# Broadcasting head 0's cumulative gate row on the tensor engine, and re-placing the k-pairs that use the seven-product scheme in both feed-forward matmuls

A Trainium2 kernel in Tile, reviewed for correctness before it was run.

## The reference

~~~python
import jax
import jax.numpy as jnp
from jax import lax
import numpy as np
D_MODEL = 2048
BATCH = 1
SEQ = 256
DEPTH = 1
CHUNK = 64
SUB_CHUNK = 16
CONV_WIDTH = 4
GDN_HEAD_DIM = 128
GDN_HEADS = D_MODEL // (2 * GDN_HEAD_DIM)
GDN_WIDTH = GDN_HEADS * GDN_HEAD_DIM
HGRN_HEAD_DIM = 128
HGRN_VALUE_DIM = 128
HGRN_HEADS = D_MODEL // (2 * HGRN_VALUE_DIM)
HGRN_WIDTH = HGRN_HEADS * HGRN_HEAD_DIM
HGRN_V_WIDTH = HGRN_HEADS * HGRN_VALUE_DIM
D_MIX = GDN_WIDTH + HGRN_V_WIDTH
IN_PROJ_WIDTH = 4 * GDN_WIDTH + 2 * GDN_HEADS + 2 * HGRN_WIDTH + 2 * HGRN_V_WIDTH
D_FF = 4 * D_MODEL
NORM_EPS = 1e-6
L2_EPS = 1e-6
kernel_name = 'hybrid_gdn_hgrn2_block'
def rms_norm(x, w):
    xf = x.astype(jnp.float32)
    y = xf * lax.rsqrt(jnp.mean(xf * xf, axis=-1, keepdims=True) + NORM_EPS)
    return (y * w.astype(jnp.float32)).astype(x.dtype)
def head_rms_norm(o, w):
    return o * lax.rsqrt(jnp.mean(o * o, axis=-1, keepdims=True) + NORM_EPS) * w.astype(jnp.float32)
def l2_normalize(t):
    return t * lax.rsqrt(jnp.sum(t * t, axis=-1, keepdims=True) + L2_EPS)
def to_heads(t, n_heads):
    b, s, _ = t.shape
    return t.reshape(b, s, n_heads, -1).transpose(0, 2, 1, 3).astype(jnp.float32)
def from_heads(t):
    b, h, s, d = t.shape
    return t.transpose(0, 2, 1, 3).reshape(b, s, h * d)
def causal_depthwise_conv(t, w):
    return lax.conv_general_dilated(
        t, w[:, None, :].astype(t.dtype), window_strides=(1,),
        padding=[(w.shape[0] - 1, 0)], dimension_numbers=('NWC', 'WIO', 'NWC'),
        feature_group_count=t.shape[-1])
def gated_delta_rule_chunked(q, k, v, beta, g):
    b_, h_, t_, dk = q.shape
    dv = v.shape[-1]
    n_chunks = t_ // CHUNK
    q, k, v, beta, g = (t.reshape(b_, h_, n_chunks, CHUNK, *t.shape[3:]) for t in (q, k, v, beta, g))
    G = jnp.cumsum(g, axis=-1)
    pos = jnp.arange(CHUNK)
    incl = pos[:, None] >= pos[None, :]
    strict = pos[:, None] > pos[None, :]
    decay = jnp.exp(jnp.where(incl, G[..., :, None] - G[..., None, :], -jnp.inf))
    kk = jnp.einsum('bhncd,bhnsd->bhncs', k, k)
    unit_lower = jnp.where(strict, beta[..., :, None] * kk * decay, 0.0) + jnp.eye(CHUNK, dtype=jnp.float32)
    rhs = beta[..., None] * jnp.concatenate([v, jnp.exp(G)[..., None] * k], axis=-1)
    sol = lax.linalg.triangular_solve(unit_lower, rhs, left_side=True, lower=True, unit_diagonal=True)
    u_v, w = sol[..., :dv], sol[..., dv:]
    attn = jnp.einsum('bhncd,bhnsd->bhncs', q, k) * decay
    q_g = q * jnp.exp(G)[..., None]
    g_last = G[..., -1:]
    k_end = k * jnp.exp(g_last - G)[..., None]
    state_decay = jnp.exp(G[..., -1])
    def step(S, xs):
        u_v_c, w_c, q_c, attn_c, k_c, sd_c = xs
        u = u_v_c - jnp.einsum('bhcd,bhde->bhce', w_c, S)
        o = jnp.einsum('bhcd,bhde->bhce', q_c, S) + jnp.einsum('bhcs,bhse->bhce', attn_c, u)
        S = S * sd_c[..., None, None] + jnp.einsum('bhcd,bhce->bhde', k_c, u)
        return S, o
    xs = tuple(jnp.moveaxis(t, 2, 0) for t in (u_v, w, q_g, attn, k_end, state_decay))
    s0 = jnp.zeros((b_, h_, dk, dv), jnp.float32)
    _, o = lax.scan(step, s0, xs)
    return jnp.moveaxis(o, 0, 2).reshape(b_, h_, t_, dv)
def hgrn2_chunked(q, k, v, log_f):
    b_, h_, t_, dk = q.shape
    dv = v.shape[-1]
    n_chunks = t_ // CHUNK
    n_sub = CHUNK // SUB_CHUNK
    b_cum = jnp.cumsum(log_f.reshape(b_, h_, n_chunks, CHUNK, dk), axis=3)
    def blocks(t):
        return jnp.moveaxis(t.reshape(b_, h_, n_chunks, n_sub, SUB_CHUNK, t.shape[-1]), 2, 0)
    sub = jnp.arange(SUB_CHUNK)
    diag_mask = (sub[:, None] >= sub[None, :])[:, :, None]
    blk = jnp.arange(n_sub)
    off_mask = (blk[:, None] > blk[None, :])[:, :, None]
    def step(S, xs):
        qc, kc, vc, bc = xs
        b_end = bc[..., -1, :]
        b_start = jnp.concatenate([jnp.zeros_like(b_end[..., :1, :]), b_end[..., :-1, :]], axis=-2)
        o_inter = jnp.einsum('bhsid,bhde->bhsie', qc * jnp.exp(bc), S)
        d_diag = jnp.exp(jnp.where(diag_mask, bc[..., :, None, :] - bc[..., None, :, :], -jnp.inf))
        a_diag = jnp.einsum('bhsid,bhsijd,bhsjd->bhsij', qc, d_diag, kc)
        q_rel = qc * jnp.exp(bc - b_start[..., None, :])
        k_rel = kc * jnp.exp(b_end[..., None, :] - bc)
        d_off = jnp.exp(jnp.where(off_mask, b_start[..., :, None, :] - b_end[..., None, :, :], -jnp.inf))
        a_off = jnp.einsum('bhxid,bhxyd,bhyjd->bhxyij', q_rel, d_off, k_rel)
        o = (o_inter + jnp.einsum('bhsij,bhsje->bhsie', a_diag, vc)
             + jnp.einsum('bhxyij,bhyje->bhxie', a_off, vc))
        b_last = b_end[..., -1, :]
        k_state = kc * jnp.exp(b_last[:, :, None, None, :] - bc)
        S = S * jnp.exp(b_last)[..., None] + jnp.einsum('bhsjd,bhsje->bhde', k_state, vc)
        return S, o
    xs = (blocks(q), blocks(k), blocks(v), blocks(b_cum))
    s0 = jnp.zeros((b_, h_, dk, dv), jnp.float32)
    _, o = lax.scan(step, s0, xs)
    return jnp.moveaxis(o, 0, 2).reshape(b_, h_, t_, dv)
def gated_deltanet_group(qkv, z, a, b, conv_w, a_log, dt_bias, norm_w):
    qkv = jax.nn.silu(causal_depthwise_conv(qkv, conv_w))
    q, k, v = jnp.split(qkv, 3, axis=-1)
    q = l2_normalize(to_heads(q, GDN_HEADS)) * (GDN_HEAD_DIM ** -0.5)
    k = l2_normalize(to_heads(k, GDN_HEADS))
    v = to_heads(v, GDN_HEADS)
    beta = jax.nn.sigmoid(b.astype(jnp.float32)).transpose(0, 2, 1)
    g = (-jnp.exp(a_log.astype(jnp.float32))
         * jax.nn.softplus(a.astype(jnp.float32) + dt_bias.astype(jnp.float32))).transpose(0, 2, 1)
    o = gated_delta_rule_chunked(q, k, v, beta, g)
    o = head_rms_norm(o, norm_w) * jax.nn.silu(to_heads(z, GDN_HEADS))
    return from_heads(o)
def hgrn2_group(q, f, i, g, lower_bound, norm_w):
    lb = lower_bound.reshape(HGRN_HEADS, 1, HGRN_HEAD_DIM)
    f_logit = to_heads(f, HGRN_HEADS)
    forget = lb + (1.0 - lb) * jax.nn.sigmoid(f_logit)
    key = (1.0 - lb) * jax.nn.sigmoid(-f_logit)
    o = hgrn2_chunked(jax.nn.silu(to_heads(q, HGRN_HEADS)), key, to_heads(i, HGRN_HEADS), jnp.log(forget))
    o = head_rms_norm(o, norm_w) * jax.nn.silu(to_heads(g, HGRN_HEADS))
    return from_heads(o)
def hybrid_token_mixer(n, w_in, conv_w, a_log, dt_bias, gdn_norm_w, lower_bound, hgrn_norm_w, w_out):
    proj = n @ w_in
    o1 = 3 * GDN_WIDTH
    o2 = o1 + GDN_WIDTH
    o3 = o2 + GDN_HEADS
    o4 = o3 + GDN_HEADS
    o5 = o4 + HGRN_WIDTH
    o6 = o5 + HGRN_WIDTH
    o7 = o6 + HGRN_V_WIDTH
    qkv_a, z_a, a_a, b_a, q_b, f_b, i_b, g_b = jnp.split(proj, [o1, o2, o3, o4, o5, o6, o7], axis=-1)
    y_a = gated_deltanet_group(qkv_a, z_a, a_a, b_a, conv_w, a_log, dt_bias, gdn_norm_w)
    y_b = hgrn2_group(q_b, f_b, i_b, g_b, lower_bound, hgrn_norm_w)
    y = jnp.concatenate([y_a, y_b], axis=-1).astype(n.dtype)
    return y @ w_out
def squared_relu_mlp(n, w1, w2):
    return jnp.square(jax.nn.relu(n @ w1)) @ w2
def setup_inputs(seed: int = 0) -> dict:
    key = jax.random.key(seed)
    ks = jax.random.split(key, 16)
    f32 = jnp.float32
    x = jax.random.normal(ks[0], (BATCH, SEQ, D_MODEL), f32)
    w_in = jax.random.normal(ks[1], (DEPTH, D_MODEL, IN_PROJ_WIDTH), f32) * D_MODEL ** -0.5
    conv_w = jax.random.normal(ks[2], (DEPTH, CONV_WIDTH, 3 * GDN_WIDTH), f32) * CONV_WIDTH ** -0.5
    gdn_a_log = jnp.log(jax.random.uniform(ks[3], (DEPTH, GDN_HEADS), f32, 1.0, 16.0))
    dt = jnp.exp(jax.random.uniform(ks[4], (DEPTH, GDN_HEADS), f32, np.log(1e-3), np.log(1e-1)))
    gdn_dt_bias = dt + jnp.log(-jnp.expm1(-dt))
    gdn_norm_w = 1.0 + 0.02 * jax.random.normal(ks[5], (DEPTH, GDN_HEAD_DIM), f32)
    hgrn_lb_logits = 0.1 * jax.random.normal(ks[6], (DEPTH + 1, HGRN_WIDTH), f32)
    hgrn_norm_w = 1.0 + 0.02 * jax.random.normal(ks[7], (DEPTH, HGRN_VALUE_DIM), f32)
    w_out = jax.random.normal(ks[8], (DEPTH, D_MIX, D_MODEL), f32) * D_MIX ** -0.5
    norm_mix_w = 1.0 + 0.02 * jax.random.normal(ks[9], (DEPTH, D_MODEL), f32)
    norm_ffn_w = 1.0 + 0.02 * jax.random.normal(ks[10], (DEPTH, D_MODEL), f32)
    w_ff1 = jax.random.normal(ks[11], (DEPTH, D_MODEL, D_FF), f32) * D_MODEL ** -0.5
    w_ff2 = jax.random.normal(ks[12], (DEPTH, D_FF, D_MODEL), f32) * D_FF ** -0.5
    norm_final_w = 1.0 + 0.02 * jax.random.normal(ks[13], (D_MODEL,), f32)
    return {'x': x, 'w_in': w_in, 'conv_w': conv_w, 'gdn_a_log': gdn_a_log,
            'gdn_dt_bias': gdn_dt_bias, 'gdn_norm_w': gdn_norm_w, 'hgrn_lb_logits': hgrn_lb_logits,
            'hgrn_norm_w': hgrn_norm_w, 'w_out': w_out, 'norm_mix_w': norm_mix_w,
            'norm_ffn_w': norm_ffn_w, 'w_ff1': w_ff1, 'w_ff2': w_ff2, 'norm_final_w': norm_final_w}
def reference(x, w_in, conv_w, gdn_a_log, gdn_dt_bias, gdn_norm_w, hgrn_lb_logits, hgrn_norm_w,
              w_out, norm_mix_w, norm_ffn_w, w_ff1, w_ff2, norm_final_w):
    lower_bounds = jnp.cumsum(jax.nn.softmax(hgrn_lb_logits.astype(jnp.float32), axis=0), axis=0)
    h = x
    for layer in range(DEPTH):
        n = rms_norm(h, norm_mix_w[layer])
        h = h + hybrid_token_mixer(n, w_in[layer], conv_w[layer], gdn_a_log[layer], gdn_dt_bias[layer],
                                   gdn_norm_w[layer], lower_bounds[layer], hgrn_norm_w[layer], w_out[layer])
        n = rms_norm(h, norm_ffn_w[layer])
        h = h + squared_relu_mlp(n, w_ff1[layer], w_ff2[layer])
    return rms_norm(h, norm_final_w)
_drawn_inputs = setup_inputs
def setup_inputs(seed=0):
    import zlib
    import numpy as np
    out = dict(_drawn_inputs(seed))
    spreads = {}
    factors = {'gdn_norm_w': 20.925,
     'hgrn_lb_logits': 8.0,
     'hgrn_norm_w': 22.84,
     'norm_mix_w': 3.188,
     'norm_ffn_w': 12.027,
     'norm_final_w': 7.697}
    for name, (base, spread) in spreads.items():
        noise = np.random.default_rng([zlib.crc32(name.encode()), seed]).standard_normal(out[name].shape)
        drawn = base * np.exp(spread * noise) if base else spread * noise
        out[name] = jnp.asarray(drawn.astype(out[name].dtype))
    for name, factor in factors.items():
        out[name] = (out[name] * factor).astype(out[name].dtype)
    return out
~~~

## The kernel before

This version passed the check below.

Parts that the change does not touch are left out, as marked.

~~~python
from contextlib import ExitStack
import concourse.bass as bass
import concourse.tile as tile
from concourse import mybir
from concourse._compat import with_exitstack
F32 = mybir.dt.float32
F32R = mybir.dt.float32r
AF = mybir.ActivationFunctionType
ALU = mybir.AluOpType
AX = mybir.AxisListType
PSUM = bass.MemoryType.PSUM
DRAM = bass.MemoryType.DRAM
P = 128
T = 256
D = 2048
KT = D // P
DFF = 8192
NH = 8
CH = 64
EPS = 1e-6
NKEEP = 130
LEVELS = (32, 16, 8, 4, 2)
NL = len(LEVELS)
NM = NL + 1
_CONST_COLS = {}
def _constants():
# ... lines 27 to 36 left out
    for n, m in enumerate(LEVELS[1:] + (1,)):
        hm[:, n if m > 1 else NM - 1] = (a // (2 * m) == b // (2 * m)) & (a % (2 * m) < m) & (b % (2 * m) >= m)
    hm[:, NM - 2] = a == b
    parts = {
# ... lines 41 to 43 left out
        "ones": np.ones((P, P)),
        "upper": same & (i <= j),
        "m0": m0,
        "m1": m1,
# ... lines 48 to 56 left out
    for name, v in parts.items():
        _CONST_COLS[name] = (at, at + v.shape[1])
        at += v.shape[1]
        cols.append(np.asarray(v, np.float32))
    return np.ascontiguousarray(np.concatenate(cols, 1))
RB, UB, MXB = 2, 1, 2
SOLVE_AT, INVERT_AT = 3, 7
@with_exitstack
def hybrid_block(ctx: ExitStack, tc: tile.TileContext, x, xt, w_in, w_ab, params, w_out, w_ff1, w_ff2,
                 norm_final_w, consts, out):
    nc = tc.nc
    PE, ACT, DVE, POOL, SP = nc.tensor, nc.scalar, nc.vector, nc.gpsimd, nc.sync
# ... lines 69 to 71 left out
    cpool = ctx.enter_context(tc.tile_pool(name="cpool", bufs=1))
    wpool = ctx.enter_context(tc.tile_pool(name="wpool", bufs=4))
    spool = ctx.enter_context(tc.tile_pool(name="spool", bufs=3))
    bpool = ctx.enter_context(tc.tile_pool(name="bpool", bufs=1))
    dpool = ctx.enter_context(tc.tile_pool(name="dpool", bufs=1, space=DRAM))
    yctx = ExitStack()
    hpool = yctx.enter_context(tc.tile_pool(name="hpool", bufs=1))
    ypool = yctx.enter_context(tc.tile_pool(name="ypool", bufs=1))
    NYA = 12
    yTa = ypool.tile([P, NYA, 2 * T], F32R, tag="yT", name="yTa")
    mctx = ExitStack()
    mp = mctx.enter_context(tc.tile_pool(name="mp", bufs=1))
    psP = mctx.enter_context(tc.tile_pool(name="psP", bufs=2, space=PSUM))
    psM = mctx.enter_context(tc.tile_pool(name="psM", bufs=MXB, space=PSUM))
    def wtile():
        return wpool.tile([P, 2048], F32, tag="w", name="w")
    def acc_p(tag):
        return psP.tile([P, 512], F32, tag=tag, name="acc")
    def mx(name):
        return psM.tile([P, 512], F32, tag="mx", name=name)
    def sv(name):
        return psM.tile([P, 512], F32, tag="sv", name=name, bufs=4 - MXB)
    last_lo = [None]
    def split(w, n, hi=None, lo=None, pieces=1, eng=DVE):
        if hi is None:
            hi = spool.tile([P, n], F32R, tag="hi", name="hi")
            lo = spool.tile([P, n], F32R, tag="lo", name="lo")
        if pieces == 1:
            ACT.copy(hi, w)
            last_lo[0] = eng.tensor_tensor(out=lo, in0=w, in1=hi.bitcast(F32), op=ALU.subtract)
        else:
            for i in range(pieces):
                s = slice(i * n // pieces, (i + 1) * n // pieces)
                split(w[:, s], None, hi[:, s], lo[:, s], eng=eng)
        return hi, lo
    big = hpool.tile([P, 2 * D], F32, tag="h", name="big")
    x3 = big.rearrange("p (k t) -> p k t", k=KT)
    cst = cpool.tile([P, NKEEP], F32, tag="cst", name="cst")
    cst_a = mp.tile([P, consts.shape[1] - NKEEP], F32, tag="cst", name="cst_a")
    prm = cpool.tile([P, NPARAM], F32, tag="prm", name="prm")
    w_first = [wtile() for _ in range(2)]
    ACT.dma_start(prm, params)
    def load(eng, dst, src, pieces):
        for a, b in pieces:
            eng.append((dst[:, a:b], src[:, a:b]))
    xs, ws = [], []
    load(xs, x3, xt, [(2 * n, 2 * n + 2) for n in range(8)])
# ... lines 119 to 123 left out
    wab = mp.tile([P, KT, 16], F32, tag="Xt", name="wab")
    def C(name):
        a, b = _CONST_COLS[name]
        return cst[:, a:b] if b <= NKEEP else cst_a[:, a - NKEEP:b - NKEEP]
    ident, ones = C("ident"), C("ones")
    eps = C("eps")
    cols, cw = prm[:, 0:50], prm[:, 50:146]
    hp = prm[:, 146:162].rearrange("p (a h) -> p a h", a=2)
    xT = bpool.tile([P, KT, 2 * T], F32R, tag="xT", name="xT")
    rB = cpool.tile([P, T], F32, tag="rB", name="rB")
    junk = mp.tile([P, 1024], F32, tag="big", name="junk")
    sums = mp.tile([P, 1024], F32, tag="u", name="sums")
# ... lines 136 to 139 left out
    warm = mx("warm")
    POOL.memset(sums[:, 0:P], 0.0)
    for _ in range(11):
        PE.matmul(warm[:, 0:P], lhsT=sums[:, 0:P], rhs=sums[:, 0:P], start=True, stop=True)
    for k in range(KT):
        to_T(xT, k, x3[:, k, :], cols[:, k:k + 1])
    ones_r = cpool.tile([P, P], F32R, tag="ones_r", name="ones_r")
    def squares(c, after):
        t = junk if c else sums
        DVE.tensor_copy(t[:, 0:1], after)
        ACT.activation(t, big[:, c * 1024:(c + 1) * 1024], AF.Square)
# ... lines 151 to 155 left out
    gnw = cpool.tile([P, 4], F32, tag="gnw", name="gnw")
# ... lines 157 to 169 left out
    par = cpool.tile([P, 6, NH], F32, tag="par", name="par")
# ... lines 171 to 174 left out
        ACT.activation(u, u, AF.Ln, bias=1.0)
    def parameters():
        l0, l1 = cols[:, 34:42], cols[:, 42:50]
        DVE.tensor_tensor(out=par[:, 2, :], in0=l0, in1=l1, op=ALU.max)
        DVE.tensor_tensor(out=par[:, 3, :], in0=l0, in1=par[:, 2, :], op=ALU.subtract)
        DVE.tensor_tensor(out=par[:, 4, :], in0=l1, in1=par[:, 2, :], op=ALU.subtract)
        ACT.activation(par[:, 3:5, :], par[:, 3:5, :], AF.Exp)
        DVE.tensor_tensor(out=par[:, 5, :], in0=par[:, 3, :], in1=par[:, 4, :], op=ALU.add)
        DVE.reciprocal(par[:, 5, :], par[:, 5, :])
        DVE.tensor_tensor(out=lb, in0=par[:, 3, :], in1=par[:, 5, :], op=ALU.mult)
        DVE.tensor_scalar(oml, lb, -1.0, 1.0, ALU.mult, ALU.add)
        DVE.tensor_scalar(gnw[:, 0:1], cols[:, 32:33], float(P) ** -0.5, None, ALU.mult)
        DVE.tensor_copy(gnw[:, 1:2], cols[:, 33:34])
    gate = cpool.tile([P, 2, 16], F32, tag="gate", name="gate")
    nsc = cpool.tile([P, 6, NH], F32, tag="nsc", name="nsc")
    def gates():
        ab = spool.tile([P, KT, 2, 16], F32R, tag="hi", name="ab")
        split(wab, None, ab[:, :, 0, :], ab[:, :, 1, :])
        pab = mx("pab")
        for k in range(KT):
            PE.matmul(pab[0:32, :], lhsT=ab[:, k].rearrange("p s c -> p (s c)"), rhs=xT[:, k, :],
                      start=(k == 0), stop=(k == KT - 1))
        abt = mp.tile([32, 2 * T], F32, tag="uz", name="abt")
        DVE.tensor_tensor(out=abt.rearrange("p (a t) -> p a t", a=2), in0=pab[0:32, :].rearrange("p (a t) -> p a t", a=2),
                          in1=rB[0:32, :].unsqueeze(1).to_broadcast([32, 2, T]), op=ALU.mult)
        pg = mx("pg")
        for hf in range(2):
            for part in range(2):
                c = part * T + hf * P
                PE.matmul(pg[:, hf * 16:(hf + 1) * 16], lhsT=abt[:, c:c + P], rhs=C("sel")[0:32, :],
                          start=(part == 0), stop=(part == 1))
        raw = mp.tile([P, 2, 16], F32, tag="raw", name="raw")
        u = mp.tile([P, 2, 16], F32, tag="gu", name="gu")
        pgv = pg[:, 0:32].rearrange("p (f c) -> p f c", f=2)
        DVE.tensor_tensor(out=raw[:, :, 0:NH], in0=pgv[:, :, 0:NH],
                          in1=hp[:, 1, :].unsqueeze(1).to_broadcast([P, 2, NH]), op=ALU.add)
        DVE.tensor_copy(raw[:, :, NH:], pgv[:, :, NH:])
        sigmoid_parts(u, raw, 32)
        ea = mp.tile([P, NH], F32, tag="ea", name="ea")
        ACT.activation(ea, hp[:, 0, :], AF.Exp)
        sp = mp.tile([P, 2, NH], F32, tag="sp", name="sp")
        DVE.scalar_tensor_tensor(out=sp, in0=raw[:, :, 0:NH], scalar=0.0, in1=u[:, :, 0:NH], op0=ALU.max, op1=ALU.add)
        DVE.scalar_tensor_tensor(out=gate[:, :, 0:NH], in0=sp, scalar=-1.0,
                                 in1=ea.unsqueeze(1).to_broadcast([P, 2, NH]), op0=ALU.mult, op1=ALU.mult)
        DVE.scalar_tensor_tensor(out=u[:, :, NH:], in0=raw[:, :, NH:], scalar=0.0, in1=u[:, :, NH:],
                                 op0=ALU.min, op1=ALU.subtract)
        ACT.activation(gate[:, :, NH:], u[:, :, NH:], AF.Exp)
        pn = mx("pn")
        g0, g1 = gate[:, 0, 0:NH], gate[:, 1, 0:NH]
        def red(n, *terms):
            for i, (m, g) in enumerate(terms):
                PE.matmul(pn[:, n * NH:(n + 1) * NH], lhsT=m, rhs=g, start=(i == 0), stop=(i == len(terms) - 1))
        red(0, (C("m0"), g0))
        red(1, (C("m1"), g0))
        red(2, (C("m2"), g0))
        red(3, (C("m2"), g0), (ones[0:CH], gate[0:CH, 1, 0:NH]))
        red(4, (C("m0"), g1))
        red(5, (C("m1"), g1))
        DVE.tensor_copy(nsc.rearrange("p a h -> p (a h)"), pn[:, 0:48])
        pr = mx("pgr")
        for hf in range(2):
            PE.matmul(pr[0:NH, hf * P:(hf + 1) * P], lhsT=gate[:, hf, 0:NH], rhs=C("upper"), start=True, stop=True)
        gr = mp.tile([NH, T], F32, tag="A", name="gr")
        ACT.copy(gr, pr[0:NH, 0:T])
        POOL.dma_start(scr_g, gr)
    tiles = [0]
    held_back = []
    between = []
    def step(ins):
        for it in between[:1]:
            with tc.issue_after(ins.ins) if ins is not None else ExitStack():
                if next(it, True):
                    between.remove(it)
    def w_next():
        n = tiles[0]
        tiles[0] += 1
        if n < 2:
            return w_first[n], n
        w = wtile()
        if n == 2:
            for c in range(4):
                SP.dma_start(w[:, c * 512:(c + 1) * 512], w_in[n][:, c * 512:(c + 1) * 512])
        else:
            SP.dma_start(w, w_in[n])
        if n == 3:
# ... lines 260 to 263 left out
    def halves_of(w, n):
        for q in range(2):
            hi, lo = split(w[:, q * 1024:(q + 1) * 1024], 1024, pieces=2 if n < 3 else 1)
            if n in (2, 3):
                squares(2 * (n - 2) + q, lo[:, 0:1].bitcast(F32))
            yield q, hi, lo
    def project(dsts, eng, bank):
        ng = len(dsts)
        accs = [bank() for _ in range(ng)]
        for kh in range(ng):
            w, n = w_next()
            for q, hi, lo in halves_of(w, n):
                hi = hi.rearrange("p (k g c) -> p k g c", g=ng, c=P)
                lo = lo.rearrange("p (k g c) -> p k g c", g=ng, c=P)
                for kk in range(8 // ng):
                    k = (2 * kh + q) * (8 // ng) + kk
                    for g in range(ng):
                        PE.matmul(accs[g], lhsT=hi[:, kk, g, :], rhs=xT[:, k, :], start=(k == 0), stop=False)
                        mm = PE.matmul(accs[g][:, T:], lhsT=lo[:, kk, g, :], rhs=xT[:, k, 0:T],
                                       start=False, stop=(k == KT - 1))
                    step(mm)
        for g in range(ng):
            lot = mp.tile([P, T], F32, tag="lot", name="lot", bufs=2)
            ACT.copy(lot, accs[g][:, T:])
            if n < 3:
                DVE.tensor_tensor(out=dsts[g], in0=accs[g][:, 0:T], in1=lot, op=ALU.add)
                held_back.append(dsts[g])
            else:
                DVE.tensor_tensor(out=lot, in0=accs[g][:, 0:T], in1=lot, op=ALU.add)
                eng.tensor_tensor(out=dsts[g], in0=lot, in1=rB, op=ALU.mult)
    tok = [None]
    def project_tokens(c):
# ... lines 296 to 308 left out
        if n == 3:
            row_scales()
            for dst in held_back:
                POOL.tensor_tensor(out=dst, in0=dst, in1=rB, op=ALU.mult)
    def tokens_out(dst):
        for hf in range(2):
            ACT.activation(dst[:, hf, :], tok[0][hf], AF.Copy, scale=rcol[:, hf:hf + 1])
    def silu(Z):
        u = mp.tile([P, 512], F32, tag="uz", name="uz")
        if len(Z.shape) == 3:
            u = u.rearrange("p (a c) -> p a c", a=2)
        sigmoid_parts(u, Z, 512)
        DVE.scalar_tensor_tensor(out=u, in0=Z, scalar=0.0, in1=u, op0=ALU.min, op1=ALU.subtract)
        ACT.activation(u, u, AF.Exp)
        DVE.tensor_tensor(out=Z, in0=Z, in1=u, op=ALU.mult)
    PA0 = big[:, 0:5 * 768].rearrange("p (n a t) -> p n a t", n=5, a=2)
    PA1 = mp.tile([P, 3, 2, 384], F32, tag="PA1", name="PA1")
    def PA(hd):
        return PA0[:, hd] if hd < 5 else PA1[:, hd - 5]
    V = mp.tile([P, NH, 2, P], F32, tag="V", name="V")
    SZ = mp.tile([P, 2, 2, 512], F32, tag="SZ", name="SZ")
    scr_g = dpool.tile([NH, T], F32, tag="scr_g", name="scr_g")
    scr_a = dpool.tile([NH, 2, 4, 32, 32], F32, tag="scr_a", name="scr_a")
    HB = 16
    scr_x = dpool.tile([NH * 8, 2, HB * HB], F32, tag="scr_x", name="scr_x")
    def gdn_project(hd):
        pre = mp.tile([P, 4, T], F32, tag="gx", name="pre").rearrange("p a t -> p (a t)")[:, 0:3 * (T + 3)]
        pre = pre.rearrange("p (a t) -> p a t", a=3)
        POOL.memset(pre[:, :, 0:3], 0.0)
        project((pre[:, 0, 3:], pre[:, 1, 3:]), POOL, lambda: acc_p("acc"))
        project((pre[:, 2, 3:],), POOL, lambda: sv("accv"))
        project_tokens(hd % 4)
        if hd % 4 == 3:
# ... lines 342 to 345 left out
    def gdn_mix(hd, pre):
        R = mp.tile([P, 3, T], F32, tag="R", name="R", bufs=RB)
# ... lines 348 to 355 left out
        u = mp.tile([P, 3, T], F32, tag="u", name="u", bufs=UB)
        sigmoid_parts(u, R, 3 * T)
        DVE.scalar_tensor_tensor(out=u, in0=R, scalar=0.0, in1=u, op0=ALU.min, op1=ALU.subtract)
        ACT.activation(u, u, AF.Exp)
        DVE.tensor_tensor(out=R, in0=R, in1=u, op=ALU.mult)
# ... lines 361 to 364 left out
        shi = mp.tile([P, 2 * T], F32R, tag="Xn", name="shi")
        slo = mp.tile([P, 2 * T], F32R, tag="Yd", name="slo")
        ACT.activation(shi, R[:, 0:2, :].rearrange("p a t -> p (a t)"), AF.Square)
        DVE.tensor_tensor(out=u[:, 0:2, :], in0=R[:, 0:2, :], in1=R[:, 0:2, :], op=ALU.mult)
        POOL.tensor_tensor(out=slo, in0=u[:, 0:2, :].rearrange("p a t -> p (a t)"), in1=shi.bitcast(F32), op=ALU.subtract)
        pss = mx("pss")
        PE.matmul(pss, lhsT=ones_r, rhs=shi, start=True, stop=False)
        PE.matmul(pss, lhsT=ones_r, rhs=slo, start=False, stop=True)
        ri = u[:, 0:2, :].rearrange("p a t -> p (a t)")
        ACT.activation(ri, pss, AF.Ln, bias=eps)
        ACT.activation(ri, ri, AF.Exp, scale=-0.5)
        qk = R[:, 0:2, :]
        DVE.tensor_tensor(out=qk, in0=qk, in1=u[:, 0:2, :], op=ALU.mult)
        big2 = mp.tile([P, 1024], F32, tag="big", name="dt")
        dt, pg = big2[:, 0:384], big2[:, 512:512 + T]
        POOL.dma_start(pg, scr_g[hd:hd + 1, :].to_broadcast([P, T]))
        DVE.tensor_tensor(out=dt[:, 0:T].rearrange("p (a t) -> p a t", t=CH),
                          in0=pg[:, 0:T].rearrange("p (a t) -> p a t", t=CH),
                          in1=nsc[:, 0:4, hd:hd + 1].to_broadcast([P, 4, CH]), op=ALU.add)
        DVE.tensor_tensor(out=dt[:, T:384].rearrange("p (a t) -> p a t", t=CH),
                          in0=pg[:, P:T].rearrange("p (a t) -> p a t", t=CH),
                          in1=nsc[:, 4:6, hd:hd + 1].to_broadcast([P, 2, CH]), op=ALU.add)
        dd = view(dt, 0, [[256, 2], [1, P]])
        DVE.tensor_tensor(out=dd, in0=dd, in1=C("causal").unsqueeze(1).to_broadcast([P, 2, P]), op=ALU.add)
        ACT.activation(dt, dt, AF.Exp)
        pk0, pk1 = mx("pk0"), mx("pk1")
        PE.matmul(pk0, lhsT=R[:, 1, 0:P], rhs=qk.rearrange("p a t -> p (a t)"), start=True, stop=True)
        PE.matmul(pk1[:, 0:T], lhsT=R[:, 1, P:T], rhs=R[:, 0:2, P:T], start=True, stop=True)
        for s, pk, n in ((0, pk0, T), (1, pk1, P)):
            o0 = s * T
            DVE.scalar_tensor_tensor(out=PA(hd)[:, :, o0:o0 + n],
                                     in0=pk[:, 0:2 * n].rearrange("p (a t) -> p a t", a=2),
                                     scalar=gate[:, s, NH + hd:NH + hd + 1],
                                     in1=dt[:, o0:o0 + n].unsqueeze(1).to_broadcast([P, 2, n]),
                                     op0=ALU.mult, op1=ALU.mult)
        for b in range(4):
            POOL.dma_start(scr_a[hd, :, b].rearrange("t s c -> s t c"),
                          view(PA(hd)[32 * b:32 * b + 32, 1, :], 32 * b, [[256, 2], [1, 32]]))
    yTb = {}
    def yT(k, a, b):
        return yTa[:, k, a:b] if k < NYA else yTb[0][:, k - NYA, a:b]
    def finish_heads(h0, nh, po, sz, group, scale, bank):
        if h0 >= NYA and not yTb:
            yTb[0] = ypool.tile([P, 2 * NH - NYA, 2 * T], F32R, tag="yb", name="yTb")
        ss = mp.tile([P, 2, nh], F32, tag=f"ss{nh}", name="ss")
        sq = mp.tile([P, P], F32, tag=f"fsq{nh}", name="fsq")
# ... lines 411 to 419 left out
        for hf, n, c in at:
            PE.transpose(pt[:, n * T + hf * P:n * T + hf * P + P], sz[:, hf, c], ident)
        src, hs = (yTa, h0) if h0 < NYA else (yTb[0], h0 - NYA)
        pt = pt.rearrange("p (a t) -> p a t", a=nh)
        hi, lo = src[:, hs:hs + nh, 0:T], src[:, hs:hs + nh, T:]
# ... lines 425 to 427 left out
    NB = 2 * NH
    def gdn_invert():
        X = mp.tile([P, HB, HB], F32, tag="X", name="X")
        for n in range(2):
            POOL.dma_start(X[64 * n:64 * n + 64], bass.AP(scr_a.tensor, scr_a.offset + n * HB * 33,
                                                          [[1024, 64], [32, HB], [1, HB]]))
        tmp = mp.tile([P, 64], F32, tag="Xt", name="Xt")
        POOL.affine_select(out=X, in_=X, compare_op=ALU.is_gt, fill=0.0, base=0, pattern=[[-1, HB], [1, HB]],
                           channel_multiplier=0)
        POOL.memset(view(X[:, 0, 0:1], 0, [[HB + 1, HB]]), 1.0)
        for j in range(HB - 1):
            nr, ncol = HB - 1 - j, j + 1
            t3 = tmp[:, 0:nr * ncol].rearrange("p (i m) -> p i m", i=nr)
            POOL.tensor_tensor(out=t3, in0=X[:, j, j + 1:].unsqueeze(2).to_broadcast([P, nr, ncol]),
                               in1=X[:, j, 0:ncol].unsqueeze(1).to_broadcast([P, nr, ncol]), op=ALU.mult)
            POOL.tensor_tensor(out=X[:, j + 1:, 0:ncol], in0=X[:, j + 1:, 0:ncol], in1=t3, op=ALU.subtract)
        POOL.affine_select(out=X, in_=X, compare_op=ALU.is_ge, fill=0.0, base=0, pattern=[[1, HB], [-1, HB]],
                           channel_multiplier=0)
        for n in range(2):
            POOL.dma_start(scr_x[:, n], X[64 * n:64 * n + 64].rearrange("p i m -> p (i m)"))
        Xq = mp.tile([P, NB, HB], F32, tag="Xt", name="Xq")
        for n in range(2):
            POOL.dma_start(Xq[64 * n:64 * n + 64], bass.AP(scr_x.tensor, scr_x.offset + n * 64 * HB,
                                                           [[HB, 64], [8 * HB * HB, NB], [1, HB]]))
        return Xq
    def gdn_solve(Xq):
        Xn = mp.tile([P, NB, 32], F32, tag="Xn", name="Xn")
        Yd = mp.tile([P, NB, 32], F32, tag="Yd", name="Yd")
# ... lines 456 to 468 left out
        Pm = mp.tile([P, NB, HB], F32, tag="Xt", name="Pm")
# ... lines 470 to 480 left out
        Y = ypool.tile([P, NB, P], F32, tag="yb", name="Y")
        XP = mp.tile([P, NB, 64], F32, tag="X", name="XP")
        X6, P6 = XP[0:64], XP
        POOL.memset(Y, 0.0)
        POOL.memset(X6, 0.0)
        for b in range(4):
            DVE.tensor_copy(Y[32 * b:32 * b + 32, :, 32 * b:32 * b + 32], Yd[32 * b:32 * b + 32])
# ... lines 488 to 494 left out
        LH = [(64 * u, 64 * u + 32, slice(64 * u, 64 * u + 32), slice(64 * u + 32, 64 * u + 64)) for u in range(2)]
# ... lines 496 to 542 left out
        for q in range(NH // 4):
# ... lines 544 to 550 left out
            ACT.copy(V[:, hs, 0, :], pw.rearrange("p (a e) -> p a e", a=4))
            pr = sv("pr")
            for n in range(4):
                hd = 4 * q + n
                PE.matmul(pr[:, n * P:(n + 1) * P], lhsT=PA(hd)[:, 1, P:T], rhs=V[:, hd, 0, :], start=True, stop=True)
                if n % 2:
                    yield
            DVE.tensor_tensor(out=V[:, hs, 1, :], in0=V[:, hs, 1, :], in1=pr.rearrange("p (a e) -> p a e", a=4),
                              op=ALU.subtract)
            pw = sv("pw1")
# ... lines 561 to 577 left out
    def hgrn_project(hd):
        R = mp.tile([P, 3, T], F32, tag="R", name="R", bufs=RB)
# ... lines 580 to 585 left out
        if hd % 2 == 1:
            ig[0] = mp.tile([P, 2, 512], F32, tag="ig", name="ig", bufs=2)
# ... lines 588 to 590 left out
    def hgrn_mix(hd, R):
# ... lines 592 to 594 left out
        u = mp.tile([P, 3, T], F32, tag="u", name="u", bufs=UB)
# ... lines 596 to 601 left out
        gx = mp.tile([P, 4, T], F32, tag="gx", name="gx")
# ... lines 603 to 608 left out
        BIG = 2.0 ** 63
# ... lines 610 to 616 left out
        E = mp.tile([P, NL + 2, T], F32, tag="big", name="E")
# ... lines 618 to 627 left out
        ec = mp.tile([P, 4], F32, tag="ec", name="ec")
# ... lines 629 to 637 left out
        L = mp.tile([P, 2, 2, CH], F32, tag="L", name="L")
# ... lines 639 to 669 left out
        rd = mp.tile([P, 2, 32], F32, tag="rd", name="rd")
        DVE.tensor_reduce(out=rd, in_=md.rearrange("p t n c -> p t c n"), op=ALU.add, axis=AX.X)
        A = mp.tile([P, 384], F32, tag="A", name="A")
        for t in range(2):
            eng.tensor_tensor(out=A[:, t * T:t * T + P].rearrange("p (b c) -> p b c", b=4),
                              in0=rd[:, t, :].unsqueeze(1).to_broadcast([P, 4, 32]),
                              in1=C("blk").unsqueeze(2).to_broadcast([P, 4, 32]), op=ALU.mult)
        ACT.copy(A[:, P:T], pa[:, P:T])
        ACT.copy(view(A[0:64], 64, [[T, 2], [1, 64]]), view(pa[0:64], 64, [[T, 2], [1, 64]]))
# ... lines 679 to 691 left out
    for n in range(2 * NH):
        if n + 1 < 2 * NH:
            nx = gdn_project(n + 1) if n + 1 < NH else hgrn_project(n + 1 - NH)
            if n + 1 >= NH and n % 2 == 0:
                igs[(n + 1 - NH) // 2] = ig[0]
        if n < NH:
            gdn_mix(n, st)
        else:
            hgrn_mix(n - NH, st)
        if n == INVERT_AT:
            Xn.append(gdn_invert())
        st = nx
    while between:
        step(None)
    mctx.close()
    psA = ctx.enter_context(tc.tile_pool(name="psA", bufs=4, space=PSUM))
    psB = ctx.enter_context(tc.tile_pool(name="psB", bufs=4, space=PSUM))
    def acc_a():
        return psA.tile([P, 512], F32, tag="acc", name="acc")
    def acc_b():
        return psB.tile([P, 512], F32, tag="accb", name="accb")
    wp2 = ctx.enter_context(tc.tile_pool(name="wp2", bufs=2, side="right"))
    tq = ctx.enter_context(tc.tile_pool(name="tq", bufs=1, side="right"))
    t1 = ExitStack()
    tp = t1.enter_context(tc.tile_pool(name="tp", bufs=1, side="right"))
    pairs = [0]
    def split_pair(w):
        n = pairs[0] = pairs[0] + 1
        pool, t = (spool, "") if n % 5 < 3 else (wp2, "2")
        return split(w, None, *[pool.tile([P, 1024], F32R, tag=p + t, name=p + t) for p in ("hi", "lo")])
    KP = KT // 2
    SUMS = ((2, 4, 6), (1, 2, 4, 6))
    WITH_SUMS = (2, 1, 4, 6)
    sets = bpool.tile([P, 8192], F32R, tag="xT", name="sets")
    sets2 = tp.tile([P, 3 * 1792], F32R, tag="s2", name="sets2")
    plain = [kp for kp in range(KP) if kp not in SUMS[0]]
    def a_plain(kp):
        n = plain.index(kp)
        return sets[:, n * 1024:(n + 1) * 1024].rearrange("p (k s) -> p k s", k=2)
    def a_sums(kp):
        n = WITH_SUMS.index(kp)
        t, at = (sets2, (n - 1) * 1792) if n else (sets, 6144)
        return t[:, at:at + 1792].rearrange("p (s n t) -> p s n t", s=2, n=7)
    h = hpool.tile([P, 2 * D], F32, tag="h", name="h").rearrange("p (f c) -> p f c", f=2)
    scr_h = dpool.tile([2, P, D], F32, tag="scr_h", name="scr_h")
# ... lines 737 to 739 left out
    op = octx.enter_context(tc.tile_pool(name="op", bufs=1))
    sqj = op.tile([P, 1024], F32, tag="sqj", name="sqj")
    fs = cpool.tile([P, 16], F32, tag="fs", name="fs")
# ... lines 743 to 747 left out
    def blocks(kp, acc):
# ... lines 749 to 759 left out
        X = op.tile([P, 8, P], F32, tag="X", name="X", bufs=2)
# ... lines 761 to 768 left out
    for nh in range(2):
        acc = (acc_a, acc_b)[nh]
        accs = [acc() for _ in range(4)]
        for kp in range(8):
            w = wtile()
            SP.dma_start(w, w_out[nh * 8 + kp])
            for kk in range(2):
                k = 2 * kp + kk
                wk = w[:, kk * 1024:(kk + 1) * 1024]
                hi, lo = split(wk, 1024) if nh == 0 else split_pair(wk)
                for hf in range(2):
                    for a, ww in ((0, hi), (T, hi), (0, lo)):
# ... lines 781 to 791 left out
        for kp in range(nh * 4, nh * 4 + 4):
            if nh == 0:
                blocks(kp, acc)
            else:
                fills.append(lambda kp=kp: blocks(kp, acc_b))
    NF = DFF // P
    NG = NF // 2
    NGR = 8
# ... lines 800 to 802 left out
    AT = ((1, 0), (2, 3))
# ... lines 804 to 808 left out
    def halves(hl):
        return [[t[:, c * 512:(c + 1) * 512] for t in hl] for c in range(2)]
    def turn(ng, n, src, acc):
        half, hf = n // 2, n % 2
        pt = acc()
        for c in range(4):
            PE.transpose(pt[:, c * P:(c + 1) * P], src[:, c * P:(c + 1) * P], ident)
        kp = 4 * ng + 2 * half
        ACT.activation(view(g(kp), (0 if hf else P), [[4 * P, 2], [3 * P if hf else P, 2], [1, P]]),
                       pt.rearrange("p (a k t) -> p a k t", a=2, k=2), AF.Square)
    def plain_quad(E, A, B, first, last, n_fill=0, last3=False):
        def one(n, kk):
            hf, c = divmod(n, 2)
            product(E[n], A(kk, hf), B[kk][c], first and kk == 0, (last or last3 and n == 3) and kk == 1)
        for n, kk in [(n, kk) for n in range(4) for kk in range(2)] if last else \
                [(n, kk) for kk in range(2) for n in range(4)]:
            one(n, kk)
# ... lines 826 to 831 left out
    def sum_quad(E, M, A, w, a0, z0):
        TT = tq.tile([P, 2048], F32, tag="TT", name="TT")
        B = [w[:, c * 512:(c + 1) * 512] for c in range(4)]
# ... lines 835 to 842 left out
        B11 = [tq.tile([P, 512], F32R, tag=t, name=t) for t in ("hi4", "lo4")]
# ... lines 844 to 848 left out
            product(dst, A[a], b, a0 and m, z0 and m)
    def joins(M):
        p1, p5, p6, p7 = M
        C4 = cp.tile([P, 4, 512], F32, tag="C", name="C4")
        ACT.copy(C4[:, 0], p1)
        DVE.tensor_tensor(out=C4[:, 1], in0=p6, in1=C4[:, 0], op=ALU.add)
        DVE.tensor_tensor(out=C4[:, 2], in0=p5, in1=C4[:, 1], op=ALU.add)
        DVE.tensor_tensor(out=C4[:, 3], in0=p7, in1=C4[:, 2], op=ALU.add)
        DVE.tensor_tensor(out=C4[:, 1], in0=p7, in1=C4[:, 1], op=ALU.add)
        return C4
    c1 = ExitStack()
    for ng in range(NGR):
        bank_e, bank_m = (acc_a, acc_b) if ng % 2 == 0 else (acc_b, acc_a)
        E = [bank_e() for _ in range(4)]
        M = None
        with_sums = SUMS[min(ng, 1)]
        for kp in range(KP):
            w = wtile()
            SP.dma_start(w, w_ff1[ng * KP + kp])
            if kp not in with_sums:
                st = a_plain(kp)
                plain_quad(E, lambda kk, hf: [st[:, kk, c + hf * P:c + hf * P + P] for c in (0, T)], plain_weights(w),
                           kp == 0, kp == KP - 1, 0 if kp == 0 else 2)
                if kp == 0:
                    fill(4 if 1 in with_sums else 2)
                if ng == 0 and kp == 1:
                    for hf in range(2):
                        DVE.tensor_tensor(out=fs[:, 4 + hf:5 + hf], in0=fs[:, 2 * hf:2 * hf + 1],
                                          in1=fs[:, 2 * hf + 1:2 * hf + 2], op=ALU.add)
                    DVE.tensor_scalar(fs[:, 4:6], fs[:, 4:6], 1.0 / D, EPS, ALU.mult, ALU.add)
                    DVE.reciprocal(fs[:, 6:8], fs[:, 4:6])
                    octx.close()
                    yctx.close()
                    fp = ctx.enter_context(tc.tile_pool(name="fp", bufs=1))
                    gt += [fp.tile([P, NG // 2, 4 * P], F32, tag=f"g{i}", name=f"g{i}") for i in range(2)]
                    cp = c1.enter_context(tc.tile_pool(name="cp", bufs=1))
                continue
            if M is None:
                M = [bank_m() for _ in range(4)]
            st = a_sums(kp)
            sum_quad(E, M, [(st[:, 0, n, :], st[:, 1, n, :]) for n in range(7)], w, kp == with_sums[0],
                     kp == with_sums[-1])
            if kp == with_sums[-1]:
                C4 = joins(M)
        for at, p in ((0, E[0]), (2, E[1]), (1, E[2]), (3, E[3])):
            DVE.tensor_tensor(out=C4[:, at], in0=p, in1=C4[:, at], op=ALU.add)
            ACT.activation(C4[:, at], C4[:, at], AF.Relu)
            fills.append(lambda ng=ng, at=at, src=C4[:, at], acc=bank_e: turn(ng, at, src, acc))
    t1.close()
    f2 = ctx.enter_context(tc.tile_pool(name="f2", bufs=1, side="right"))
    tail = bpool.tile([P, 8192], F32, tag="xT", name="tail")
    h, nfw, o0 = tail[:, 0:2 * D].rearrange("p (f c) -> p f c", f=2), tail[:, 2 * D:3 * D], tail[:, 3 * D:]
    for hf in range(2):
        SP.dma_start(h[:, hf, :], scr_h[hf])
    SP.dma_start(nfw, norm_final_w.unsqueeze(0).to_broadcast([P, D]))
    fin = cpool.tile([P, 12], F32, tag="fin", name="fin")
    sqf = f2.tile([P, 512], F32, tag="sqf", name="sqf")
    o = [o0, None]
    NP = 5
# ... lines 908 to 917 left out
    def row_rstd(hf, n, last):
        s = fin[:, 2 * NP + hf:2 * NP + hf + 1]
        DVE.tensor_reduce(out=s, in_=fin[:, hf * NP:hf * NP + n], op=ALU.add, axis=AX.X)
        DVE.tensor_scalar(s, s, D * EPS, None, ALU.add)
        def go():
            r = fin[:, hf * NP + last:hf * NP + last + 1]
            DVE.tensor_tensor(out=r, in0=r, in1=s, op=ALU.add)
            POOL.tensor_tensor(out=r, in0=r, in1=C("nhalf"), op=ALU.pow)
            return r
        return go
    def scaled(hf, eng, a, b, s):
        if eng is ACT:
            ACT.activation(h[:, hf, a:b], o[hf][:, a:b], AF.Copy, scale=s)
        else:
            DVE.tensor_scalar(h[:, hf, a:b], o[hf][:, a:b], s, None, ALU.mult)
        (ACT if eng is ACT else SP).dma_start(out[0, hf * P:(hf + 1) * P, a:b], h[:, hf, a:b])
    SUMS2 = (2, 5, 8, 11, 14, 17, 20, 23, 26, 28)
    TAIL = 2
    KP2 = NF // 2
    def a2_plain(kp):
        gs = f2.tile([P, 2, 4, P], F32R, tag="gs", name="gs", bufs=3)
        split(g(kp).rearrange("p (n t) -> p n t", n=4), None, gs[:, 0], gs[:, 1])
        return lambda kk, hf: (gs[:, 0, AT[kk][hf]], gs[:, 1, AT[kk][hf]])
    def a2_sums(kp):
        X, S = g(kp).rearrange("p (n t) -> p n t", n=4), f2.tile([P, 4, P], F32, tag="S", name="S")
        DVE.tensor_tensor(out=S[:, 0], in0=X[:, 0], in1=X[:, 3], op=ALU.add)
        DVE.tensor_tensor(out=S[:, 1], in0=S[:, 0], in1=X[:, 1], op=ALU.subtract)
        DVE.tensor_tensor(out=S[:, 2], in0=X[:, 1], in1=X[:, 0], op=ALU.subtract)
        DVE.tensor_tensor(out=S[:, 3], in0=X[:, 2], in1=S[:, 1], op=ALU.subtract)
        st = f2.tile([P, 2, 7, P], F32R, tag="st", name="st")
        split(X[:, 1:4], None, st[:, 0, 0:3], st[:, 1, 0:3])
        split(S, None, st[:, 0, 3:7], st[:, 1, 3:7])
# ... lines 950 to 953 left out
    for q in range(2):
        bank_e, bank_m = bank_m, bank_e
        E = [bank_e() for _ in range(4)]
        M = None
        held = []
        for kp in range(KP2):
            w = wtile()
            SP.dma_start(w, w_ff2[q * KP2 + kp])
            if kp in SUMS2:
                if M is None:
                    M = [bank_m() for _ in range(4)]
                sum_quad(E, M, a2_sums(kp), w, kp == SUMS2[0], kp == SUMS2[-1])
                if kp == SUMS2[-1]:
                    C4 = joins(M)
                    for n in range(4):
                        add_to_h(n % 2, q * 1024 + n // 2 * 512, C4[:, n])
                    if q == 1:
                        c1.close()
                        o[1] = ctx.enter_context(tc.tile_pool(name="op2", bufs=1)).tile([P, D], F32, tag="o1", name="o1")
                        weighted(1, 0, 1024)
                continue
            A, B = a2_plain(kp), plain_weights(w)
            if kp >= KP2 - TAIL:
                held.append((kp, A, B))
                continue
            plain_quad(E, A, B, kp == 0, False, 2 if kp == 1 else 0, q == 1 and kp == KP2 - TAIL - 1)
            if kp == 0:
                fill(2)
        def finish(n, c0=0, cols=512, bank=None):
            hf, c = divmod(n, 2)
            for kp, A, B in held:
                for kk in range(2):
                    bh, bl = B[kk][c]
                    if bank is None:
                        product(E[n], A(kk, hf), (bh, bl), False, kp == KP2 - 1 and kk == 1)
                    else:
                        product(bank, A(kk, hf), (bh[:, c0:c0 + cols], bl[:, c0:c0 + cols]),
                                kp == KP2 - TAIL and kk == 0, kp == KP2 - 1 and kk == 1)
        if q == 0:
            for n in range(4):
                finish(n)
                if n < 2:
                    piece(0, n, n * 512, n * 512 + 512, E[n])
                else:
                    piece(1, n - 2, (n - 2) * 512, (n - 2) * 512 + 512, E[n], False)
    add_to_h(1, 1536, E[3])
# ... lines 1000 to 1003 left out
    for c in range(4):
        scaled(0, ACT if c == 1 else DVE, c * 512, (c + 1) * 512, s)
    finish(2)
    piece(1, 2, 1024, 1536, E[2])
# ... lines 1008 to 1016 left out
NPARAM = 162
def _laid_out(i):
# ... lines 1019 to 1024 left out
    G, H = NH * P, NH * P * 4 + 16
# ... lines 1026 to 1054 left out
def kernel(**inputs):
# ... lines 1056 to 1062 left out
    for name, a in _laid_out({n: _np.asarray(v) for n, v in inputs.items()}).items():
        a = _np.ascontiguousarray(a)
        arrays[f"in_{name}_dram"] = a
        args.append(nc.dram_tensor(f"in_{name}_dram", a.shape, _mybir.dt.from_np(a.dtype), kind="ExternalInput").ap())
    args.append(nc.dram_tensor("out_0_dram", (1, T, D), F32, kind="ExternalOutput").ap())
# ... lines 1068 to 1072 left out
~~~

## The change

Head 0's gated-delta decay row no longer goes out to DRAM and back. A one-row matmul spreads row 0 of `gr` over the 128 partitions, in the unused half of the `pgr` bank, and `gdn_mix(0)` reads it there, so the first mix starts without waiting for two DMAs. In the feed-forward part, the last `w_ff1` group treats k-pair 1 as a plain product, as the first group does. `SUMS2` starts later and is spaced differently, so that the joined products fall where the engines have room.

~~~diff
--- before.py
+++ after.py
@@ -186,8 +186,9 @@
         DVE.tensor_scalar(gnw[:, 0:1], cols[:, 32:33], float(P) ** -0.5, None, ALU.mult)
         DVE.tensor_copy(gnw[:, 1:2], cols[:, 33:34])
     gate = cpool.tile([P, 2, 16], F32, tag="gate", name="gate")
     nsc = cpool.tile([P, 6, NH], F32, tag="nsc", name="nsc")
+    first_g = []
     def gates():
         ab = spool.tile([P, KT, 2, 16], F32R, tag="hi", name="ab")
         split(wab, None, ab[:, :, 0, :], ab[:, :, 1, :])
         pab = mx("pab")
@@ -236,8 +237,10 @@
             PE.matmul(pr[0:NH, hf * P:(hf + 1) * P], lhsT=gate[:, hf, 0:NH], rhs=C("upper"), start=True, stop=True)
         gr = mp.tile([NH, T], F32, tag="A", name="gr")
         ACT.copy(gr, pr[0:NH, 0:T])
         POOL.dma_start(scr_g, gr)
+        PE.matmul(pr[:, T:2 * T], lhsT=C("upper")[0:1, 0:P], rhs=gr[0:1, :], start=True, stop=True)
+        first_g.append(pr[:, T:2 * T])
     tiles = [0]
     held_back = []
     between = []
     def step(ins):
@@ -376,9 +379,12 @@
         qk = R[:, 0:2, :]
         DVE.tensor_tensor(out=qk, in0=qk, in1=u[:, 0:2, :], op=ALU.mult)
         big2 = mp.tile([P, 1024], F32, tag="big", name="dt")
         dt, pg = big2[:, 0:384], big2[:, 512:512 + T]
-        POOL.dma_start(pg, scr_g[hd:hd + 1, :].to_broadcast([P, T]))
+        if hd:
+            POOL.dma_start(pg, scr_g[hd:hd + 1, :].to_broadcast([P, T]))
+        else:
+            pg = first_g[0]
         DVE.tensor_tensor(out=dt[:, 0:T].rearrange("p (a t) -> p a t", t=CH),
                           in0=pg[:, 0:T].rearrange("p (a t) -> p a t", t=CH),
                           in1=nsc[:, 0:4, hd:hd + 1].to_broadcast([P, 4, CH]), op=ALU.add)
         DVE.tensor_tensor(out=dt[:, T:384].rearrange("p (a t) -> p a t", t=CH),
@@ -860,9 +866,9 @@
     for ng in range(NGR):
         bank_e, bank_m = (acc_a, acc_b) if ng % 2 == 0 else (acc_b, acc_a)
         E = [bank_e() for _ in range(4)]
         M = None
-        with_sums = SUMS[min(ng, 1)]
+        with_sums = SUMS[int(0 < ng < NGR - 1)]
         for kp in range(KP):
             w = wtile()
             SP.dma_start(w, w_ff1[ng * KP + kp])
             if kp not in with_sums:
@@ -930,9 +936,9 @@
             ACT.activation(h[:, hf, a:b], o[hf][:, a:b], AF.Copy, scale=s)
         else:
             DVE.tensor_scalar(h[:, hf, a:b], o[hf][:, a:b], s, None, ALU.mult)
         (ACT if eng is ACT else SP).dma_start(out[0, hf * P:(hf + 1) * P, a:b], h[:, hf, a:b])
-    SUMS2 = (2, 5, 8, 11, 14, 17, 20, 23, 26, 28)
+    SUMS2 = (4, 7, 10, 12, 15, 18, 20, 23, 26, 28)
     TAIL = 2
     KP2 = NF // 2
     def a2_plain(kp):
         gs = f2.tile([P, 2, 4, P], F32R, tag="gs", name="gs", bufs=3)
~~~

## The check

The check is the build for the chip, then a run in the instruction-level simulator with its race detector on. The run must end, and the outputs must be finite and agree with the reference within bounds. The ways it can end:

A. it passes
B. a data race: two accesses to the same memory (SBUF, PSUM or DRAM) that nothing orders, a PSUM bank conflict among them
C. a semaphore race: a wait that different increments can meet, or an increment or clear that is not ordered with a wait and can change what the wait sees
D. deadlock or hang: instructions wait on each other for ever, whether the build finds the cycle, the simulator stops, or the run times out
E. NaN or inf turns up in an output or on the way
F. wrong values: finite, but they differ from the reference by more than the check allows
G. a read of memory that was never written or still holds another tile's data, or an access out of bounds
H. the build refuses the kernel: no space, an operand or instruction that the hardware rules do not allow, or a check of the builder such as low-precision accumulation
I. the chip stops the program with an error

## The review, before the run

**PSUM slot of `pgr`.** `mx` has two slots. `pr` is the last `mx` tile in `gates()`. In `gdn_mix(0)`, `pss` takes the other slot, and `pk0` comes only after both `dt` reads of `pg`. Those reads need `pr`, `nsc` and the `big` tile, not `pss` or `pk0`, so no slot cycle is visible. The projections use `acc` and `sv` tags where shown.

**Flags and ordering in that bank.** The new `start=True` matmul writes columns 256 to 511. The earlier results in columns 0 to 255 are complete, and `ACT.copy(gr, ...)` reads them before the new matmul can run, because `gr` is its `rhs`. By the Trainium skill's PSUM page, `first_mm` clears bits, not data. All 128 output partitions are written, so nothing is read unwritten.

**Operands.** `lhsT` is [1,128], `rhs` is [1,256], and both start at partition 0. Each DVE add takes one PSUM input and one SBUF input. All are legal.

**`scr_g`.** It is still written, and heads 1 to 7 still read it. For head 0, columns 512 and up of `big2` are neither written nor read.

**`with_sums` at ng = 7.** `SUMS[0]` makes kp 1 plain. `a_plain(1)` is index 1 of `plain = [0,1,3,5,7]`. It lies in `sets`, which stays live and already serves group 0. The four `turn` fills drain as 2 at kp 0 and 2 at kp 1, before `M` is opened at kp 2.

**`SUMS2`.** It still has ten entries and still ends at 28, so the join and `TAIL` are unchanged. `M` opens at kp 4, after the fills. `g(kp)` has one layout for both routes, and both cut `w` into 512-column blocks. Safe.

**The place that deserves the least trust** is the stationary operand `lhsT=C("upper")[0:1, 0:P]`. To broadcast, this row must be 1 in all 128 columns. The constant is `"upper": same & (i <= j)`. The definition of `same` is not shown, but its use fixes it.

`pr = gate.T @ upper` gives the cumulative gate. `red` then gives each 64-token chunk its own offset: `nsc` 0 differs from 1, and `nsc` 3 adds `ones[0:CH]` times the gates of the preceding chunk. Those offsets are needed only if `pr` restarts every 64 tokens. A 128-token cumsum would need one offset per half. So `same` is a 64-block mask, and row 0 of `upper` is 1 in columns 0 to 63 and 0 in columns 64 to 127.

The matmul therefore puts G on partitions 0 to 63 and zero on partitions 64 to 127. `C("ones")[0:1, 0:P]` would have been the right row.

For head 0 and s in 64..127, t ≥ s, t in chunk 1, `dt` should be G_t − G_s ≤ 0. It becomes −G_s, which is positive. The causal term masks only s > t. Tokens 192 to 255 suffer the same through `dt[:, T:384]`.

Size: `a` has standard deviation about 3.2 (norm weight 3.188), `dt_bias` is about −7 to −2, and exp(a_log) is 1 to 16. A middling head has mean softplus about 0.18, so |G| at the chunk end is about 64 × 0.18 × 8 ≈ 90. fp32 exp overflows near 88.7.

If exp itself stays finite, the triangular inverse multiplies these entries along chains of up to 64 tokens. An end value near −G = 15 is then enough to overflow. Inf times a masked zero, or `hi`/`lo` splitting of inf, gives NaN, and `w_out` spreads it. Only a head with very slow decay would stay finite and merely be wrong.

Chances: A 7%, B 1%, C 1%, D 3%, E 64%, F 20%, G 1%, H 2%, I 1%.

Forecast: E.

## The result

The version produced NaN or inf.

~~~text
NonfiniteError: Xt_2301 has 9 nonfinite elements, 0.11160714285714285%
~~~

## The repair

A later version passed the same check. Against the failing version:

~~~diff
--- before.py
+++ after.py
@@ -232,19 +232,19 @@
         red(4, (C("m0"), g1))
         red(5, (C("m1"), g1))
         DVE.tensor_copy(nsc.rearrange("p a h -> p (a h)"), pn[:, 0:48])
         pr = mx("pgr")
         for hf in range(2):
             PE.matmul(pr[0:NH, hf * P:(hf + 1) * P], lhsT=gate[:, hf, 0:NH], rhs=C("upper"), start=True, stop=True)
         gr = mp.tile([NH, T], F32, tag="A", name="gr")
         ACT.copy(gr, pr[0:NH, 0:T])
         POOL.dma_start(scr_g, gr)
-        PE.matmul(pr[:, T:2 * T], lhsT=C("upper")[0:1, 0:P], rhs=gr[0:1, :], start=True, stop=True)
+        PE.matmul(pr[:, T:2 * T], lhsT=ones_r[0:1, :].bitcast(F32), rhs=gr[0:1, :], start=True, stop=True)
         first_g.append(pr[:, T:2 * T])
     tiles = [0]
     held_back = []
     between = []
     def step(ins):
         for it in between[:1]:
             with tc.issue_after(ins.ins) if ins is not None else ExitStack():
                 if next(it, True):
                     between.remove(it)
~~~

## Why

The fault is in the line added to `gates()`:

`PE.matmul(pr[:, T:2 * T], lhsT=C("upper")[0:1, 0:P], rhs=gr[0:1, :], start=True, stop=True)`

With one contraction row, output partition p receives `upper[0, p] * gr[0, t]`. To spread head 0's row over all partitions, row 0 of `upper` must be 1 in all 128 columns. The constant is `"upper": same & (i <= j)`. The definition of `same` is left out above, but its use fixes it as a mask of 64-token blocks. `pr = gate.T @ upper` is the cumulative gate, and `red` gives each of the four chunks its own offset, as a cumsum that restarts every 64 tokens needs. Row 0 of `upper` is then 1 in columns 0 to 63 and 0 after them.

So partitions 64 to 127 of `first_g[0]` hold finite zeros. In `gdn_mix(0)`, the two `dt` additions on those partitions give the offset alone. Where `dt` should be G_t − G_s, at most zero for t ≥ s, it becomes −G_s, which is positive. The causal term masks only s > t, so `ACT.activation(dt, dt, AF.Exp)` produces large factors instead of decays. They go into `PA(0)`, from there through `scr_a` into `X`, and reach `gdn_invert()`.

The message leads to the statement. Nine elements at 0.11160714…% means 9 / 8064, and 8064 = 128 × 63. The only tile shown with the name `Xt` is `tmp`. The write through `t3` has nr × ncol elements per partition, with `nr, ncol = HB - 1 - j, j + 1`. That is 63 at j = 6 (9 × 7) and at j = 8 (7 × 9), and at no other j. The reported values are therefore the `op=ALU.mult` product of one of those two trips.

At step j the product joins a matrix entry to an already eliminated row, so it holds chains of up to j + 1 links. fp32 ends near e^88.7. With links of equal size, seven links overflow at about e^12.7 each and nine at about e^9.9, an estimate from the loop alone. That this product was reported, and not `dt` or `PA`, indicates that the exponentials were still finite and that the inversion overflowed.

The repair changes one operand: `lhsT=ones_r[0:1, :].bitcast(F32)`. The lines that fill `ones_r` are not shown, but its use in `pss` as a sum over all partitions needs ones throughout, so every partition gets G_t and the exponents under the causal mask are at most zero again. This cures the arithmetic and does not merely silence the check.

The rest of the change stays in the version that passed: `first_g`, the `if hd:` branch, the use of the free half of the `pgr` bank, the `with_sums` choice for the last group, and the new `SUMS2`. None of them caused this failure.

The evidence does not settle whether the trip was j = 6 or j = 8, or which lanes held the nine elements. The message does not say whether they were inf or NaN; if both operands of the product were still finite, they were inf. The lines of `_constants()` that define `same` are not shown. That the one-operand repair passes agrees with the 64-block reading.

## On a chip

Yes, it would do harm on a chip. The Trainium skill, page "TensorE: Matmul & The Clock Gate", gives a matmul as `lhsT.T @ rhs`, so the chip would put the same zeros on partitions 64 to 127, and the fp32 products in `gdn_invert()` would overflow in the same way. This rests on that page and the code; it was not run on a chip.

## The review in hindsight

The review named the line, the cause and the letter. The deciding step was to recover `same`, whose definition is left out, from its consumers: "Those offsets are needed only if `pr` restarts every 64 tokens." From there row 0 of `upper` could be written out column by column.

Its account of where the overflow shows is looser. It put first that "fp32 exp overflows near 88.7", while the message points to a product in `gdn_invert()` with the exponentials apparently still finite. It gave the inversion as the second path, and that is the one that occurred.

It also spoke of "chains of up to 64 tokens". `HB = 16` and `for j in range(HB - 1):` show that this stage inverts blocks of 16, so its chains have at most 15 links. The reported product has at most seven or nine. For chains that short, the figure of "−G = 15" is not shown to be enough. It is an end value: with an even gate, the exponents of seven links from the start of the last block of 16 sum to about 85, below 88.7, and those of nine to about 112, before the beta and key-product factors.

The replacement it proposed, `C("ones")[0:1, 0:P]`, was not run. The repair took a row of `ones_r` instead, which serves the same purpose.

## What to carry to other kernels

When a constant made for one job is borrowed for another, write out the exact row or column that the new use reads, over all 128 partitions. A row of a block-triangular mask is not a row of ones. If the constant's definition is not at hand, its consumers often fix it, as the per-chunk offsets did here. Where an exponent stays at most zero only because two terms cancel, losing one term on some partitions can turn into overflow several stages later, so an element count in the message helps to find the statement.
